# A change to a kernel

A Trainium2 kernel in Tile. Each change is traced through the code before it is run; then its result is given, and at the end why.

## The inputs

From the reference program:

~~~python
D_MODEL = 1024
BATCH = 1
SEQ = 256
DEPTH = 2
N_MIXERS = 2
N_POOL_LAYERS = (DEPTH + 1) // 2
N_DN_LAYERS = DEPTH // 2
RMS_EPS = 1e-6
POOL_WINDOWS = (2, 4, 8, 16)
POOL_GROUPS = len(POOL_WINDOWS)
POOL_GROUP_DIM = D_MODEL // POOL_GROUPS
DN_HEAD_DIM = 128
DN_HEADS = D_MODEL // DN_HEAD_DIM
DN_KEY_DIM = DN_HEADS * DN_HEAD_DIM
DN_CONV = 4
DN_CHUNK = 64
DN_IN_DIM = 4 * DN_KEY_DIM + 2 * DN_HEADS
DENSE_FF = 2816
N_EXPERTS = 8
TOP_K = 2
EXPERT_FF = 3584
DEPTH_2 = 1
MEM_LEN = 256
HD = 64
SB_HEADS = 8
FOX_HEADS = 8
MEM_HEADS = 4
MEM_HD = 128
D_SB = SB_HEADS * HD
D_FOX = FOX_HEADS * HD
D_MEM = MEM_HEADS * MEM_HD
N_BRANCH = 3
D_FF = 4 * D_MODEL
BLOCK_Q = 128
EPS = 1e-6
NEG_INF = -1e30
SPLITS = (D_SB, D_SB, D_SB, D_FOX, D_FOX, D_FOX, FOX_HEADS, D_MEM, N_BRANCH * D_MODEL)
D_IN = sum(SPLITS)
_drawn_inputs = setup_inputs
def setup_inputs(seed=0):
    out = dict(first_inputs(seed))
    for name, value in second_inputs(seed + 1).items():
        if name != "x":
            out[name + "_2"] = value
    return out
def setup_inputs(seed=0):
    import zlib
    import numpy as np
    out = dict(_drawn_inputs(seed))
    spreads = {}
    factors = {'g_mix_norm_2': 5.423,
     'g_mem_norm_2': 8.0,
     'g_fox_q_2': 8.0,
     'g_fox_k_2': 8.0,
     'g_mem_q_2': 8.0,
     'g_mem_k_2': 8.0,
     'g_mlp_norm_2': 9.36}
    for name, (base, spread) in spreads.items():
        noise = np.random.default_rng([zlib.crc32(name.encode()), seed]).standard_normal(out[name].shape)
        drawn = base * np.exp(spread * noise) if base else spread * noise
        out[name] = __import__('jax').numpy.asarray(drawn.astype(out[name].dtype))
    for name, factor in factors.items():
        out[name] = (out[name] * factor).astype(out[name].dtype)
    return out
~~~

## The kernel

This version passes the check below. Parts that the changes do not touch are left out, as marked.

~~~python
import math
from contextlib import ExitStack, contextmanager, nullcontext
import numpy as np
import concourse.bass as bass
import concourse.tile as tile
from concourse import mybir
from concourse._compat import with_exitstack
F32 = mybir.dt.float32
F32R = mybir.dt.float32r
BF16 = mybir.dt.bfloat16
I32 = mybir.dt.int32
AF = mybir.ActivationFunctionType
OP = mybir.AluOpType
AX = mybir.AxisListType
PSUM = bass.MemoryType.PSUM
D = 1024
NT = 256
KD = D // 128
FF0 = 2816
FF1 = 4096
NE = 8
FE = 3584
FFC = (1024, 1024, 1024, 512)
RAW_D = 3072
RAW_M = 4096
RAWS_M = 8
FIRST_M = (2048, 2048)
SPARE_2 = list(range(2, 6)) + list(range(85, 91))
LN_EXP = "natural_log_exp_and_others"
EPS = 1e-6
NEG = -1.0e30
HD = 64
OFF_SBQ, OFF_SBK, OFF_SBV = 0, 512, 1024
OFF_FQ, OFF_FK, OFF_FV = 1536, 2048, 2560
OFF_FL, OFF_MQ, OFF_GT = 3072, 3080, 3592
def tblk(name, c0, k=KD, w=128):
    return (name, "t", c0, k, w)
def nrow(name, r0, c0, w, k=1):
    return (name, "n", r0, c0, w, k)
def ffn_units(pairs, up_units, down):
    out = []
    for i in range(pairs + 1):
        if i < pairs:
            out += up_units(i)
        if i:
            out += [nrow(down, 2 * (i - 1) + r, 0, D) for r in range(2)]
    return out
# ... lines 48 to 63 left out
def plan_moe():
    u, last = [], []
    for e in range(NE):
        f0 = 0
        for w in FFC:
            for name in ("moe_w_gate", "moe_w_up"):
                u += [(name, "e", e, k, f0, w) for k in range(KD)]
            u += last
            last = [("moe_w_down", "e", e, (f0 + f) // 128, 0, D) for f in range(0, w, 128)]
            f0 += w
    return u + last
# ... lines 75 to 77 left out
    def nat(c0):
        return [nrow(w, j, c0, 512, 2) for j in range(0, KD, 2)]
    def branch(i, name):
        r = []
        for b in range(0, 8, 2):
            r += [tblk(w, OFF_GT + i * 1024 + (b + j) * 128) for j in range(2)]
            r += [tblk(name, (b + j) * 128, 4) for j in range(2)]
        return r
# ... lines 86 to 97 left out
def unit_cols(u):
    kind = u[1]
    if kind == "t":
        return u[3] * u[4]
    if kind == "n":
        return u[4] * u[5]
    if kind == "g":
        return 512
    return u[5]
def pack_tiles(units, cap, first=()):
    tiles, cur, n = [], [], 0
    for u in units:
        c = unit_cols(u)
        if n + c > (first[len(tiles)] if len(tiles) < len(first) else cap):
            tiles.append((cur, n))
            cur, n = [], 0
        cur.append(u)
        n += c
    tiles.append((cur, n))
    return tiles
# ... lines 118 to 121 left out
        _, _, c0, k, n = u
        return w[:k * 128, c0:c0 + n].reshape(k, 128, n).transpose(1, 0, 2).reshape(128, k * n)
    if kind == "n":
        _, _, r0, c0, n, k = u
# ... lines 126 to 128 left out
    _, _, e, r, c0, n = u
    return w[e, r * 128:(r + 1) * 128, c0:c0 + n]
def lay_stream(inp, units, cap, first=()):
    tiles = pack_tiles(units, cap, first)
# ... lines 133 to 167 left out
def slot_const():
    f = np.broadcast_to(np.arange(128), (128, 128))
    quad = np.arange(128)[:, None] // 32 == np.arange(4)
    return np.concatenate([f % 64, 64 + f % 32, quad], axis=1).astype(np.float32)
def band_const():
    s = np.arange(128)[:, None]
    t = np.arange(256)[None, :]
    out = np.zeros((128, 4, 2, 256), np.float32)
    for g, w in enumerate((2, 4, 8, 16)):
        cnt = np.minimum(t + 1, w)
        for sc in range(2):
            d = t - (s + sc * 128)
            out[:, g, sc] = ((d >= 0) & (d < w)) * 1.0 - (d == 0) * cnt
    return out.reshape(128, 2048)
# ... lines 182 to 195 left out
SMALL_COLS = [("conv", 96), ("ng", 1), ("fqg", 1), ("fkg", 1), ("mqg", 1), ("mkg", 1),
# ... lines 197 to 202 left out
    sm = small_cols(inp)
# ... lines 204 to 215 left out
CH = [(r, c) for r in range(2) for c in range(2)]
def cs(c):
    return slice(c * 128, (c + 1) * 128)
class Stream:
    def __init__(self, kb, units, src, cap, first=(), spare=()):
        self.kb, self.src, self.cap = kb, src, cap
        self.raw = None
        self.tiles = pack_tiles(units, cap, first)
# ... lines 224 to 230 left out
        self.offs = [0]
        for _, n in self.tiles:
# ... lines 233 to 237 left out
    def load(self, pieces=1):
        i = self.next_load
        if i >= len(self.tiles):
            return
        n = self.tiles[i][1]
        r = self.raw.tile([128, self.cap], F32, name="raw")
        step = n // pieces
        for c in range(0, n, step):
            ap = bass.AP(tensor=self.src.tensor, offset=self.src.offset + self.offs[i] * 128 + c,
                         ap=[[n, 128], [1, step]])
            self.kb.nc.sync.dma_start(r[:, c:c + step], ap)
        self.loaded[i] = r
        self.next_load += 1
    def plain(self, expect=None):
        u = self.units[self.i]
        assert expect is None or u[0] == expect, (u, expect)
        t, c = self.where[self.i]
        self.i += 1
        while self.next_load <= t:
            self.load()
        return self.loaded[t][:, c:c + unit_cols(u)]
    def nxt(self, expect=None):
        nc = self.kb.nc
        n = unit_cols(self.units[self.i])
        raw = self.plain(expect)
        hi = self.kb.wsp.tile([128, 1024], F32R, name="whi")
        lo = self.kb.wsp.tile([128, 1024], F32R, name="wlo")
        eng = nc.gpsimd if self.i in self.spare else nc.vector
        with self.kb.held():
            nc.scalar.copy(hi[:, :n], raw)
            eng.tensor_tensor(lo[:, :n], raw, hi[:, :n].bitcast(F32), op=OP.subtract)
        return hi, lo
class KB:
    def __init__(self, ctx, tc, I, out):
        self.ctx, self.tc, self.I, self.out = ctx, tc, I, out
        self.nc = tc.nc
        self.r, self.sts, self.sqs = {}, {}, {}
        self.pins = [None, None, 0]
    def pool(self, name, bufs=1, **kw):
        return self.tc.tile_pool(name=name, bufs=bufs, reuse_waits="tile", **kw)
    def setup(self, wsp):
        nc, I = self.nc, self.I
# ... lines 280 to 282 left out
        self.gp = enter(pool("gp"))
# ... lines 284 to 286 left out
        self.h = self.hp.tile([128, 2, D], F32, name="h")
        x = I["x"].rearrange("(c p) d -> p c d", p=128)
        for c in range(2):
            nc.sync.dma_start(self.h[:, c], x[:, c])
        self.g0 = self.row(0)
        cc = const_cols()
        n = sum(v.shape[1] for v in cc.values())
        ct = self.cp.tile([128, n], F32, name="cst")
        nc.sync.dma_start(ct[:, :128], I["cst"][:, :128])
        self.C = {}
        o = 0
# ... lines 298 to 301 left out
        st = self.cp.tile([128, m], F32, name="smallc")
# ... lines 303 to 306 left out
        self.st = Stream(self, plan_first(), I["w_first"], RAW_D)
        self.stm = Stream(self, plan_moe(), I["w_moe"], RAW_M, FIRST_M)
        self.st2 = Stream(self, plan_second(), I["w_second"], RAW_D, spare=SPARE_2)
        def rest():
            nc.sync.dma_start(ct[:, 128:], I["cst"][:, 128:])
            nc.sync.dma_start(st, I["small"])
        self.rest = rest
    def start(self):
        self.st.load(self.st.tiles[0][1] // 1024)
        self.hsum(self.h, 0)
        self.hsum(self.h, 1)
    def row(self, i):
        g = self.gp.tile([128, D], F32, name="grow", bufs=2)
        r = self.I["rows"]
        self.nc.sync.dma_start(g, bass.AP(tensor=r.tensor, offset=r.offset + i * D, ap=[[0, 128], [1, D]]))
        return g
    def mm3(self, out, l, r, first, last):
        mm = self.nc.tensor.matmul
        mm(out, l[0], r[0], start=first, stop=False)
        mm(out, l[0], r[1], start=False, stop=False)
        mm(out, l[1], r[0], start=False, stop=last)
    def split_ps(self, hi, lo, ps):
        self.last_hi = self.nc.scalar.copy(hi, ps)
        self.last_lo = self.nc.vector.tensor_tensor(lo, ps, hi.bitcast(F32), op=OP.subtract)
    def hold(self, act, dve, units):
        self.pins = [act, dve, units]
    def first(self, ins, others):
        for o in others:
            self.tc.add_manual_dep(o.ins, ins.ins.name,
                                   mybir.DependencyInfo(mybir.DependencyClass.NoSync, mybir.DependencyReason.DATA),
                                   reason="order of the chain")
    def soon(self, n):
        return self.tc.high_priority(offset=n) if n else nullcontext()
    @contextmanager
    def held(self):
        if self.pins[2] <= 0:
            yield
            return
        self.pins[2] -= 1
        with self.tc.issue_after(self.pins[0].ins), self.tc.issue_after(self.pins[1].ins):
            yield
    @contextmanager
    def behind(self, last=None):
        hi, lo = last or (self.last_hi, self.last_lo)
        with self.tc.issue_after(hi.ins), self.tc.issue_after(lo.ins):
            yield
    def guess(self, y, x):
        self.nc.vector.tensor_scalar(y.bitcast(I32), x.bitcast(I32), -0.5, float(0x5F3759DF), op0=OP.mult, op1=OP.add)
    def rsqrt(self, x, pool, cols, name="rq"):
        V = self.nc.vector
        t = pool.tile([128, cols], F32, name=name + "t")
        y = pool.tile([128, cols], F32, name=name)
        self.guess(y, x)
        for _ in range(3):
            V.tensor_tensor(t, y, y, op=OP.mult)
            V.scalar_tensor_tensor(t, t, -0.5, x, op0=OP.mult, op1=OP.mult)
            V.scalar_tensor_tensor(y, t, 1.5, y, op0=OP.add, op1=OP.mult)
        return y
    def rsqrt1(self, x, name):
        V, pool = self.nc.vector, self.sp
        m = pool.tile([128, 1], F32, name=name + "m")
        t = pool.tile([128, 1], F32, name=name + "t")
        y = pool.tile([128, 1], F32, name=name)
        self.guess(y, x)
        V.tensor_scalar(m, x, -0.5, None, op0=OP.mult)
        for _ in range(3):
            V.scalar_tensor_tensor(t, y, m, y, op0=OP.mult, op1=OP.mult)
            V.scalar_tensor_tensor(y, t, 1.5, y, op0=OP.add, op1=OP.mult)
        return y
    def sumsq(self, x, c, name="ss"):
        s = self.sp.tile([128, 2], F32, name=name)
        for i in range(2):
            self.sqs[c, i] = self.square(x[:, c, i * 512:(i + 1) * 512], s[:, i:i + 1])
        return s
    def square(self, x, out, pool=None):
        j = pool.tile([128, 512], F32, name="junk2", bufs=2) if pool else self.gp.tile([128, 512], F32, name="junk")
        self.last_sq = self.nc.scalar.activation(j, x, AF.Square, scale=1.0 / 32, accum_out=out)
        return self.last_sq
    def hsum(self, x, c, r=None):
        s = self.sumsq(x, c)
        t = self.sp.tile([128, 1], F32, name="st")
        self.sts[c] = self.nc.vector.scalar_tensor_tensor(t, s[:, 0:1], EPS, s[:, 1:2], op0=OP.add, op1=OP.add)
        (self.r if r is None else r)[c] = self.rsqrt1(t, "r%d" % c)
    def norm_t(self, h, g, pool, ps, dst=None, name="xn", tname="xT", tag="pt", r=None, tpool=None, prio=1000,
               late=(), tight=False):
        nc = self.nc
        r = r or self.r
        los = []
        xn = dst or pool.tile([128, 2, D], F32, name=name)
        hi = (tpool or pool).tile([128, KD, NT], F32R, name=tname + "h")
        lo = (tpool or pool).tile([128, KD, NT], F32R, name=tname + "l")
        for c in range(2):
            with self.soon(prio):
                for q in range(2):
# ... lines 401 to 405 left out
                    p = ps.tile([128, 4, 128], F32, name=tag)
# ... lines 407 to 415 left out
    def lin_t(self, st, xT, out, name, k=KD):
        w = st.nxt(name)
        for j in range(k):
            self.mm3(out, (w[0][:, j * 128:(j + 1) * 128], w[1][:, j * 128:(j + 1) * 128]),
                     (xT[0][:, j], xT[1][:, j]), j == 0, j == k - 1)
    def rows_acc(self, ws, xs, acc, first, last):
        for c in range(2):
            for i, (w, x) in enumerate(zip(ws, xs)):
                for n in range(2):
                    self.mm3(acc[c][n], (x[0][:, c * 128:(c + 1) * 128], x[1][:, c * 128:(c + 1) * 128]),
                             (w[0][:, n * 512:(n + 1) * 512], w[1][:, n * 512:(n + 1) * 512]),
                             first and i == 0, last and i == len(ws) - 1)
    def small_n(self, st, xT, name, n, pool, ps, tag="pt"):
        nc = self.nc
        w = st.nxt(name)
        p = ps.tile([128, NT], F32, name=tag)
# ... lines 432 to 434 left out
        t = pool.tile([n, NT], F32, name="sm%d" % n)
        nc.scalar.copy(t, p[:n])
        p = ps.tile([128, 2, n], F32, name=tag)
# ... lines 438 to 440 left out
    def lin_n(self, st, xT, acc, name, k=KD, group=4):
        for j in range(0, k, group):
            ws = [st.nxt(name) for _ in range(group)]
            xs = [(xT[0][:, j + i], xT[1][:, j + i]) for i in range(group)]
            self.rows_acc(ws, xs, acc, j == 0, j + group == k)
    def acc_tiles(self, ps):
        return [[ps.tile([128, 512], F32, name="acc%d%d" % (c, n)) for n in range(2)] for c in range(2)]
    def add_acc(self, acc):
        self.late = []
        for c in range(2):
            with self.soon(1000):
                for n in range(2):
                    s = self.h[:, c, n * 512:(n + 1) * 512]
                    ins = self.nc.vector.tensor_tensor(s, acc[c][n], s, op=OP.add)
                    if c:
                        self.late.append(ins)
                self.hsum(self.h, c)
    def pool_layer(self, st):
        nc, tc, I = self.nc, self.tc, self.I
        with self.pool("pl", 1) as pl, self.pool("plps", 4, space=PSUM) as ps, \
# ... lines 461 to 465 left out
            band = pl.tile([128, 4, 2, NT], F32, name="band")
            nc.sync.dma_start(band, I["band"].rearrange("p (g s t) -> p g s t", g=4, s=2))
            bandr = pl.tile([128, 4, 2, NT], F32R, name="bandr")
            nc.scalar.copy(bandr, band)
            uh = pl.tile([128, 2, D], F32R, name="uh")
            ul = pl.tile([128, 2, D], F32R, name="ul")
# ... lines 472 to 475 left out
            mh = pl.tile([128, KD, NT], F32R, name="mh", tag="xTh")
            ml = pl.tile([128, KD, NT], F32R, name="ml", tag="xTl")
            for b in range(0, KD, 2):
                p = ps.tile([128, 2, NT], F32, name="pt")
# ... lines 480 to 488 left out
            for c in range(2):
                for q in range(2):
                    p = ps.tile([128, 2, NT], F32, name="pt")
# ... lines 492 to 498 left out
                    y = pl.tile([128, 2, NT], F32, name="ysc", bufs=2)
# ... lines 500 to 506 left out
    def ffn(self, st, row, pairs, up, down, gate=None, last=False, at=-1, extra=None):
        nc, tc = self.nc, self.tc
        with self.pool("ff", 1) as pl, self.pool("ffps", 4, space=PSUM) as ps, \
# ... lines 510 to 516 left out
            def block(name):
                p = ps.tile([128, 2, NT], F32, name="pt")
                for r in range(2):
                    self.lin_t(st, xT, p[:, r], name)
                return p
            for i in range(pairs + 1):
                cur = None
                if i == at:
                    with self.behind():
                        extra(ps)
                if i < pairs:
                    t = pl.tile([128, 2, NT], F32, name="hid", bufs=2)
                    if gate:
                        pg = block(gate)
                        nc.scalar.activation(t, pg, AF.Silu)
                        pu = block(up)
                        nc.vector.tensor_tensor(t, pu, t, op=OP.mult)
# ... lines 534 to 537 left out
                    th = pl.tile([128, 2, NT], F32R, name="hidh", bufs=2)
                    tl = pl.tile([128, 2, NT], F32R, name="hidl", bufs=2)
# ... lines 540 to 549 left out
            for c in range(2):
                for n in range(2):
                    sl = slice(n * 512, (n + 1) * 512)
                    nc.vector.tensor_tensor(self.h[:, c, sl], acc[c][n], self.h[:, c, sl], op=OP.add)
                    (nc.sync, nc.scalar)[n].dma_start(o[:, c, sl], self.h[:, c, sl])
    def deltanet(self, st):
        tc = self.tc
        with self.pool("dn", 1) as pl, self.pool("dnps", 2, space=PSUM) as pa, \
                self.pool("dnpm", 1, space=PSUM) as pm:
            with self.pool("dnx", 1) as px:
                _, xT = self.norm_t(self.h, self.row(2), px, pa, tpool=pl)
                dec = self.dn_decay(st, xT, pl, pm)
                self.memory(st, pa, pm)
                self.mems.close()
            with self.pool("dnw", 2) as wk:
                self.dn_core(st, xT, dec, pl, wk, pa, pm)
    def dn_decay(self, st, xT, pl, pm):
        nc, C = self.nc, self.C
        mm = nc.tensor.matmul
        V = nc.vector
        p = self.small_n(st, xT, "dn_w_in", 16, pl, pm, tag="pm3")
        beta = pl.tile([128, 2, 8], F32, name="beta")
        a = pl.tile([128, 2, 8], F32, name="ain")
        V.tensor_tensor(a, p[:, :, 8:16], C["dtb"][:, None, :].to_broadcast([128, 2, 8]), op=OP.add)
        e = pl.tile([128, 2, 8], F32, name="ebt")
# ... lines 575 to 578 left out
        gd = pl.tile([128, 2, 8], F32, name="gdec")
        self.softplus(gd, a, pl, [128, 2, 8])
        al = pl.tile([128, 8], F32, name="expal")
        nc.scalar.activation(al, C["alog"], AF.Exp)
        V.scalar_tensor_tensor(gd, gd, -1.0, al[:, None, :].to_broadcast([128, 2, 8]), op0=OP.mult, op1=OP.mult)
        p = pm.tile([128, 2, 8], F32, name="pm3")
        mm(p, C["tri"], gd, start=True, stop=True)
        gc = pl.tile([128, 2, 8], F32, name="gcum")
        nc.scalar.copy(gc, p)
        ngc = pl.tile([128, 2, 8], F32, name="ngcum")
        V.tensor_scalar(ngc, gc, -1.0, None, op0=OP.mult)
        egc = pl.tile([128, 2, 8], F32, name="egcum")
        nc.scalar.activation(egc, gc, AF.Exp)
        p = pm.tile([128, 2, 8], F32, name="pm3")
        mm(p, C["ones"], gd, start=True, stop=True)
        ekd = pl.tile([128, 2, 8], F32, name="ekd")
# ... lines 595 to 597 left out
    def dn_core(self, st, xT, dec, pl, wk, pa, pm):
        nc, C = self.nc, self.C
        mm = nc.tensor.matmul
        V = nc.vector
        beta, gd, gc, ngc, egc, ekd = dec
        def proj(part, hp):
            ps = pa.tile([128, 2, NT], F32, name="pt")
            for r in range(2):
                self.lin_t(st, xT, ps[:, r], "dn_w_in")
            return ps
        def conv(part, hp, y):
            ps = proj(part, hp)
            for r in range(2):
                blk = part * 8 + 2 * hp + r
                cw = C["conv"][:, blk * 4:blk * 4 + 4]
                nc.scalar.activation(y[:, r], ps[:, r], AF.Copy, scale=cw[:, 3:4])
                for j in (2, 1, 0):
                    s = 3 - j
                    V.scalar_tensor_tensor(y[:, r, s:], ps[:, r, :NT - s], cw[:, j:j + 1], y[:, r, s:],
                                           op0=OP.mult, op1=OP.add)
            nc.scalar.activation(y, y, AF.Silu)
        def normed(part, hp, y):
            p = pm.tile([128, 4, 128], F32, name="pn", bufs=2)
            for i, (r, c) in enumerate(CH):
                nc.tensor.transpose(p[:, i], y[:, r, cs(c)], C["ident"])
            s = wk.tile([128, 4], F32, name="l2s")
            for i in range(4):
                j = wk.tile([128, 128], F32, name="ojunk")
# ... lines 626 to 629 left out
            n = wk.tile([128, 4, 128], F32, name="l2n", bufs=1)
            V.tensor_tensor(n, p, rs[:, :, None].to_broadcast([128, 4, 128]), op=OP.mult)
            p = pm.tile([128, 2, NT], F32, name="pn", bufs=2)
# ... lines 633 to 635 left out
            if part == 1:
                kd = wk.tile([128, 2, 128], F32, name="kdec", bufs=4)
# ... lines 638 to 642 left out
        for s in (2, 4, 8, 16, 32, 64):
            self.lev[s] = wk.tile([128, 4, 128 if s < 64 else 64], F32, name="lev%d" % s, bufs=1)
            if s < 64:
                nc.gpsimd.memset(self.lev[s], 0.0)
        dts = []
        for hp in range(4):
            p = pm.tile([128, 4, 128], F32, name="pn", bufs=2)
            dt = wk.tile([128, 4, 128], F32, name="decay", bufs=4)
# ... lines 651 to 657 left out
        for hp in range(4):
            qk = []
            for part in range(2):
                y = wk.tile([128, 2, NT], F32, name="cv%d" % part, bufs=4)
# ... lines 662 to 665 left out
        for hp in range(4):
            vT = wk.tile([128, 2, NT], F32, name="vT")
            conv(2, hp, vT)
            z = wk.tile([128, 2, NT], F32, name="zT", tag="decay", bufs=4)
            nc.scalar.activation(z, proj(3, hp), AF.Silu)
            outs.append((self.dn_out(hp, prep[hp], vT, wk, pm, beta, egc), z))
        oT = (pl.tile([128, KD, NT], F32R, name="oTh", tag="xTh"), pl.tile([128, KD, NT], F32R, name="oTl", tag="xTl"))
        acc = [[pm.tile([128, 512], F32, name="pn", bufs=2) for n in range(2)],
               [pm.tile([128, 512], F32, name="pm%d" % n) for n in range(2)]]
        for hp in range(4):
            o, z = outs[hp]
            p = pa.tile([128, 4, 128], F32, name="pt")
# ... lines 678 to 686 left out
    def softplus(self, out, x, pool, shape):
        nc, V = self.nc, self.nc.vector
        e = pool.tile(shape, F32, name="spe")
        u = pool.tile(shape, F32, name="spu")
        d = pool.tile(shape, F32, name="spd")
# ... lines 692 to 701 left out
    def dn_solve(self, hp, qT, kT, wk, pm, beta, dt):
        nc, C = self.nc, self.C
        mm, V = nc.tensor.matmul, nc.vector
        def bank():
            return pm.tile([128, 4, 128], F32, name="pm%d" % hp)
        def b4(m):
            return m[:, None, :].to_broadcast([128, 4, 128])
# ... lines 709 to 711 left out
        N = wk.tile([128, 4, 128], F32, name="nmat", bufs=2)
# ... lines 713 to 718 left out
        QK = wk.tile([128, 4, 128], F32, name="qkd", bufs=4)
        V.tensor_tensor(QK, p, dt, op=OP.mult)
        T = wk.tile([128, 4, 64], F32, name="tinv")
        W = wk.tile([128, 4, 128], F32, name="winv", bufs=4)
# ... lines 723 to 725 left out
            def even(t):
                return t.rearrange("p q (b z s) -> p q b z s", z=2, s=s)[:, :, :, 0]
            def packed(t):
                return t[:, :, :64].rearrange("p q (b s) -> p q b s", s=s)
# ... lines 730 to 746 left out
    def dn_out(self, hp, prep, vT, wk, pm, beta, egc):
# ... lines 748 to 750 left out
        def bank():
            return pm.tile([128, 4, 128], F32, name="pm%d" % hp)
# ... lines 753 to 755 left out
        v = wk.tile([128, 4, 128], F32, name="vnat", bufs=1)
# ... lines 757 to 760 left out
        vn = wk.tile([128, 4, 128], F32, name="vnew")
# ... lines 762 to 767 left out
        S = wk.tile([128, 2, 128], F32, name="state")
# ... lines 769 to 774 left out
        qs = wk.tile([128, 4, 128], F32, name="qstate", tag="nmat", bufs=2)
# ... lines 776 to 789 left out
        o = wk.tile([128, 4, 128], F32, name="onat", tag="winv", bufs=4)
# ... lines 791 to 793 left out
        s = wk.tile([128, 4], F32, name="oss")
        for i in range(4):
            j = wk.tile([128, 128], F32, name="ojunk")
# ... lines 797 to 801 left out
    def route(self, pl, rp, ps):
# ... lines 803 to 806 left out
        trisb = rp.tile([128, 128], BF16, name="trisb")
        onesb = rp.tile([128, 128], BF16, name="onesb")
        nc.gpsimd.tensor_copy(trisb, C["tris"])
        nc.gpsimd.tensor_copy(onesb, C["ones"])
        hT = rp.tile([128, KD, NT], F32, name="hgT")
        hg = rp.tile([128, 2, D], F32, name="hg")
        self.hn = pl.tile([128, 2, D], F32, name="hn")
        slots = pl.tile([128, 260], F32, name="slots")
        nc.sync.dma_start(slots, self.I["slots"])
        C["iotas"], C["quad"] = slots[:, :256], slots[:, 256:]
        lg = pl.tile([128, 2, NE], F32, name="lg")
        for c in range(2):
            for q in range(2):
# ... lines 820 to 823 left out
                p = ps.tile([128, 4, 128], F32, name="pt")
# ... lines 825 to 829 left out
            else:
                with tc.issue_after(copied.ins):
                    nc.scalar.preload_act_table_set(LN_EXP)
                self.hold(copied, ins, 5)
            p = ps.tile([128, NE], F32, name="pt")
# ... lines 835 to 838 left out
        rank = rp.tile([128, 2, NE], F32, name="rank")
        gt = rp.tile([128, 2, NE, NE], F32, name="gt")
        eq = rp.tile([128, 2, NE, NE], F32, name="eq")
# ... lines 842 to 849 left out
        self.sel = pl.tile([128, 2, NE], F32, name="sel")
        selb = rp.tile([128, 2, NE], BF16, name="selb")
        V.tensor_scalar(selb, rank, 2.0, None, op0=OP.is_lt)
        p = ps.tile([128, 3, NE], F32, name="pt")
        mm(p[:, 0], trisb, selb[:, 0], start=True, stop=True)
        mm(p[:, 1], trisb, selb[:, 1], start=True, stop=False)
        mm(p[:, 1], onesb, selb[:, 0], start=False, stop=True)
        mm(p[:, 2], onesb, selb[:, 0], start=True, stop=False)
        mm(p[:, 2], onesb, selb[:, 1], start=False, stop=True)
        self.pos = pl.tile([128, 3, NE], F32, name="pos")
        V.tensor_copy(self.pos, p)
        V.tensor_scalar(self.sel, rank, 2.0, None, op0=OP.is_lt)
        m = rp.tile([128, 2], F32, name="mx")
# ... lines 863 to 865 left out
        self.gates = pl.tile([128, 2, NE], F32, name="gates")
        self.weigh = lg, pl.tile([128, 2], F32, name="sg")
    def gate(self):
        V = self.nc.vector
        lg, m = self.weigh
        V.tensor_tensor(lg, lg, self.sel, op=OP.mult)
        V.tensor_reduce(m, lg, axis=AX.X, op=OP.add)
        V.reciprocal(m, m)
        V.tensor_tensor(self.gates, lg, m[:, :, None].to_broadcast([128, 2, NE]), op=OP.mult)
    def mem_norm(self, rp, ps):
        nc = self.nc
        mem = rp.tile([128, 2, D], F32, name="mem")
        m = self.I["mem"].rearrange("(c p) d -> p c d", p=128)
        r = {}
        for c in range(2):
            nc.sync.dma_start(mem[:, c], m[:, c])
            self.hsum(mem, c, r=r)
        _, self.mT = self.norm_t(mem, self.row(6), rp, ps, dst=mem, tname="mT", r=r)
        self.rp = rp
    def memory(self, st, pa, pm):
        nc, C = self.nc, self.C
        acc = [pm.tile([128, 512], F32, name="pn", bufs=2) for _ in range(2)]
        self.heads(self.nat512(st, self.mT, "w_mem_kv_2", acc), 4, C["mkg"], self.mk, self.rp, pa)
        acc = [pm.tile([128, 512], F32, name="pm%d" % i) for i in range(2)]
        for c, p in enumerate(self.nat512(st, self.mT, "w_mem_kv_2", acc)):
            nc.scalar.copy(self.mv[:, c], p)
    def gather(self, e, wk, pt):
        nc, C, V = self.nc, self.C, self.nc.vector
        mm = nc.tensor.matmul
        oh = wk.tile([128, 2, 128], F32, name="oh")
# ... lines 896 to 898 left out
        if e == 0:
            with self.tc.issue_after(ins.ins):
                self.gate()
        xg = wk.tile([128, KD, 128], F32, name="xg")
        for q in range(2):
            p = pt.tile([128, 4, 128], F32, name="pt")
# ... lines 905 to 910 left out
    def spread(self, e, wk, pt):
        nc, C, V = self.nc, self.C, self.nc.vector
        og = wk.tile([128, 2, 256], F32, name="og", bufs=1)
# ... lines 914 to 916 left out
        p = pt.tile([128, 2, 2, 128], F32, name="pt")
# ... lines 918 to 920 left out
        first = wk.tile([128, 2, 128], F32, name="og1")
        nc.scalar.copy(first, p[:, 0])
        more = wk.tile([128, 4, 2, 128], F32, name="og2")
# ... lines 924 to 926 left out
    def experts(self, raws):
        with self.pool("mogu", 1, space=PSUM) as pg, self.pool("most", 3, space=PSUM) as pt, \
                self.pool("mody", 1, space=PSUM) as pd:
            with self.pool("mow", 2) as wk:
                self.expert_loop(wk, pg, pt, pd)
            raws.close()
    def expert_loop(self, wk, pg, pt, pd):
        nc, C, V = self.nc, self.C, self.nc.vector
        mm = nc.tensor.matmul
        st = self.stm
        self.pins[2] = 0
        lists, spreads = {0: self.gather(0, wk, pt)}, {}
        cnt = wk.tile([128, 1], F32, name="cntf", bufs=1)
        self.cnti = wk.tile([128, 1], I32, name="cnti", bufs=1)
        counts = wk.tile([128, NE], I32, name="counts", bufs=1)
# ... lines 942 to 944 left out
        gx = pg.tile([128, 2, 256], F32, name="gx")
        self.dx = pd.tile([128, 512], F32, name="dx")
        dx, tx = self.dx[:, :256], gx[:, 0].rearrange("p (j f) -> p j f", j=2)
        for t in (gx, self.dx):
            V.memset(t, 0.0)
        self.rare(pg, pt, pd)
        chunks = [(e, c) for e in range(NE) for c in range(len(FFC))]
        acc = {}
        count = {}
        prev = None
        def main(p, xg, ws, w):
            for k in range(KD):
                for s in range(2):
                    mm(p[s * 64:(s + 1) * 64, :w], xg[:, k, 0:64], ws[k][:, s * w:(s + 1) * w],
                       start=k == 0, stop=k == KD - 1)
        def extra(e, r, xg, ws, w):
            with self.tc.If(count[e] > 64):
                for k in range(KD):
                    for q in range(4):
                        mm(gx[q * 32:(q + 1) * 32, r, :w], xg[:, k, 64:96], ws[k][:, q * w:(q + 1) * w],
                           start=k == 0, stop=k == KD - 1, skip_group_check=True)
        def extra_down(hTx, ws, c):
            n = len(ws) // 4
            for f, w in enumerate(ws):
                g, j = divmod(f, n)
                for q in range(4):
                    mm(dx[q * 32:(q + 1) * 32], hTx[:, j, g * 32:(g + 1) * 32], w[:, q * 256:(q + 1) * 256],
                       start=c == 0 and f == 0, stop=c == len(FFC) - 1 and f == len(ws) - 1, skip_group_check=True)
        for i in range(len(chunks) + 1):
            cur = None
            if i < len(chunks):
# ... lines 976 to 981 left out
                p = pg.tile([128, 512], F32, name="pg")
                main(p, xg, wg, w // 2)
                extra(e, 0, xg, wg, w // 4)
                hid = wk.tile([128, 512], F32, name="hid")
                nc.scalar.activation(hid[:, :w // 2], p[:, :w // 2], AF.Silu)
                wu = [st.plain("moe_w_up") for _ in range(KD)]
                p = pg.tile([128, 512], F32, name="pu")
# ... lines 989 to 991 left out
                hidx = wk.tile([128, 256], F32, name="hidx")
# ... lines 993 to 998 left out
            if prev:
                e0, c0, hT, hTx = prev
                if c0 == 0:
                    acc[e0] = pd.tile([128, 512], F32, name="dacc")
# ... lines 1003 to 1008 left out
            if i < len(chunks):
                p = pt.tile([128, 4, 128], F32, name="pt")
                for j in range(w // 256):
                    nc.tensor.transpose(p[:, j], hid[:, j * 128:(j + 1) * 128], C["ident"])
                cur_hT = wk.tile([128, 4, 128], F32, name="hT")
                nc.scalar.copy(cur_hT[:, :w // 256], p[:, :w // 256])
                with self.tc.If(count[e] > 64):
                    for j in range(w // 512):
                        nc.tensor.transpose(tx[:, j], hidx[:, j * 128:(j + 1) * 128], C["ident"])
                cur_hTx = wk.tile([128, 2, 128], F32, name="hTx")
                V.tensor_copy(cur_hTx[:, :w // 512], tx[:, :w // 512])
                cur = (e, c, cur_hT, cur_hTx)
            if prev:
                with self.tc.If(count[e0] > 64):
                    extra_down(hTx, wd, c0)
            if prev and c0 == len(FFC) - 1:
                first, more = spreads.pop(e0)
                y = wk.tile([128, 512], F32, name="y", bufs=1)
                nc.scalar.copy(y, acc.pop(e0))
                yx = wk.tile([128, 256], F32, name="yx", bufs=1)
                V.tensor_copy(yx, dx)
                for t in range(2):
                    ps = [pt.tile([128, 512], F32, name="pt") for _ in range(2)]
                    for n in range(2):
                        mm(ps[n], first[n * 64:(n + 1) * 64, t], y[n * 64:(n + 1) * 64], start=True, stop=True)
                    with self.tc.If(count[e0] > 64):
                        for n in range(4):
                            mm(ps[n // 2][:, (n % 2) * 256:(n % 2 + 1) * 256], more[:, n, t], yx,
                               start=False, stop=True, skip_group_check=True)
                    for n in range(2):
                        hs = self.h[:, t, n * 512:(n + 1) * 512]
                        self.late = [V.tensor_tensor(hs, ps[n], hs, op=OP.add)]
            prev = cur
    def block2(self, st):
        nc, V = self.nc, self.nc.vector
        with self.pool("b2", 1) as pl, ExitStack() as first:
            px = first.enter_context(self.pool("b2x", 1))
            with self.pool("b2ps", 3, space=PSUM) as pa, self.pool("b2pm", 1, space=PSUM) as pm:
                xT, finish = self.entry(px, pl, pa)
                lf, nF = self.forget(st, xT, pl, pm)
# ... lines 1049 to 1056 left out
                first.close()
                with self.pool("b2w", 2) as wk:
                    self.mix(st, xT, (q, k, v), lf, nF, pl, wk, pa, pm)
    def qkv(self, pl):
        return [pl.tile([128, 4, NT], F32, name=n, bufs=2) for n in ("q2", "k2")] + \
            [pl.tile([128, 2, 512], F32, name="v2", bufs=2)]
    def nat(self, st, xT, pa, t):
        acc = [pa.tile([128, 512], F32, name="pt") for _ in range(2)]
        for c, p in enumerate(self.nat512(st, xT, "w_in_2", acc)):
            self.nc.scalar.copy(t[:, c], p)
        return [t[:, c] for c in range(2)]
    def entry(self, px, pl, ps):
        nc, V = self.nc, self.nc.vector
        hg = px.tile([128, 2, D], F32, name="hg")
        r2 = {}
        ss = [[self.sp.tile([128, 2], F32, name=n) for n in ("ss", "ss2")] for _ in range(2)]
        def cut(t, c, q):
            return t[:, c, q * 512:(q + 1) * 512]
        def scale(eng, c, q):
            return eng.tensor_tensor(cut(hg, c, q), cut(self.h, c, q), self.gf[:, q * 512:(q + 1) * 512], op=OP.mult)
        def square(i, c, q):
            return self.square(cut((self.h, hg)[i], c, q), ss[c][i][:, q:q + 1], px)
        for c in range(2):
            scale(nc.gpsimd, c, 0)
            square(0, c, 0)
        self.first(scale(V, 0, 1), self.late)
# ... lines 1083 to 1085 left out
        t1, t2 = [[self.sp.tile([128, 1], F32, name=n) for _ in range(2)] for n in ("st", "st2")]
# ... lines 1087 to 1092 left out
        _, xT = self.norm_t(hg, self.gm, px, ps, r=r2, tpool=pl, prio=0, tight=True)
        self.hold(sq, self.last_xn, 5)
        last = self.last_hi, self.last_lo
        with self.behind():
            nc.scalar.preload_act_table_set(LN_EXP)
        def finish():
            with self.behind(last):
                for c in range(2):
                    V.tensor_scalar(self.h[:, c], hg[:, c], self.rsqrt1(t1[c], "r%d" % c), None, op0=OP.mult)
        return xT, finish
    def pair_t(self, st, xT, name, pa, k=KD):
        p = pa.tile([128, 2, NT], F32, name="pt")
        for r in range(2):
            self.lin_t(st, xT, p[:, r], name, k)
        return p
    def nat512(self, st, xT, name, acc):
        for k in range(0, KD, 2):
            w = st.nxt(name)
            for c in range(2):
                cs = slice(c * 128, (c + 1) * 128)
                for r in range(2):
                    self.mm3(acc[c], (xT[0][:, k + r, cs], xT[1][:, k + r, cs]),
                             (w[0][:, r * 512:(r + 1) * 512], w[1][:, r * 512:(r + 1) * 512]),
                             k + r == 0, k + r == KD - 1)
        return acc
    def heads(self, ps2, n, gain, out, wk, ps, tag="pt", bufs=None):
        nc, V = self.nc, self.nc.vector
        w = 512 // n
        for c in range(2):
            sq = wk.tile([128, 512], F32, name="hsq", tag="e2")
            nc.scalar.activation(sq, ps2[c], AF.Square)
            s = wk.tile([128, n], F32, name="hs%d" % n)
# ... lines 1125 to 1129 left out
            p = ps.tile([128, 4, 128], F32, name=tag, bufs=bufs)
# ... lines 1131 to 1133 left out
    def forget(self, st, xT, pl, pm):
# ... lines 1135 to 1137 left out
        fl = pl.tile([128, 2, 8], F32, name="fl")
        V.tensor_tensor(fl, p, C["bf"][:, None, :].to_broadcast([128, 2, 8]), op=OP.add)
        V.tensor_scalar(fl, fl, -1.0, None, op0=OP.mult)
        lf = pl.tile([128, 2, 8], F32, name="lf")
        self.softplus(lf, fl, pl, [128, 2, 8])
        p = pm.tile([128, 2, 8], F32, name="po")
        mm(p[:, 0], C["tri"], lf[:, 0], start=True, stop=True)
        mm(p[:, 1], C["tri"], lf[:, 1], start=True, stop=False)
        mm(p[:, 1], C["ones"], lf[:, 0], start=False, stop=True)
        nF = pl.tile([128, 2, 8], F32, name="nF")
        nc.scalar.copy(nF, p)
        return lf, nF
    def mix(self, st, xT, first, lf, nF, pl, wk, pa, pm):
        nc, C, V = self.nc, self.C, self.nc.vector
        mk, mv = self.mk, self.mv
        def nat(t):
            return self.nat(st, xT, pa, t)
        def o_tiles():
            return (pl.tile([128, 4, NT], F32R, name="oh2", bufs=3), pl.tile([128, 4, NT], F32R, name="ol2", bufs=3))
        raw = pl.tile([128, 2, 2, 512], F32, name="fqk", tag="merged")
        def branch(i, o, name):
            for b in range(0, KD, 2):
                p = self.pair_t(st, xT, "w_in_2", pa)
                t = wk.tile([128, 2, NT], F32, name="gate")
                ins = nc.scalar.activation(t, p, AF.Sigmoid)
                with self.tc.issue_after(ins.ins):
                    nc.scalar.preload_act_table_set(LN_EXP)
                p = self.pair_t(st, o, name, pa, 4)
                m = merged[:, b:b + 2]
                V.tensor_tensor(t if i else m, p, t, op=OP.mult)
                if i:
                    V.tensor_tensor(m, m, t, op=OP.add)
# ... lines 1170 to 1174 left out
        fg = pl.tile([128, 1], F32, name="fg")
        V.tensor_scalar(fg, C["fqg"], HD ** -0.5, None, op0=OP.mult)
        self.heads(nat(raw[:, 0]), 8, fg, q, wk, pm, tag="pr", bufs=2)
        self.heads(nat(raw[:, 1]), 8, C["fkg"], k, wk, pm, tag="pr", bufs=2)
        nat(v)
        ofx = o_tiles()
        for hb in range(4):
            self.fox(hb, q, k, v, lf, nF, ofx, wk, pm)
        mq = pl.tile([128, 4, NT], F32, name="mq", tag="q2", bufs=2)
        self.heads(nat(pl.tile([128, 2, 512], F32, name="mqn", tag="v2", bufs=2)), 4, C["mqg"], mq, wk, pm, tag="pr", bufs=2)
# ... lines 1185 to 1187 left out
        merged = pl.tile([128, KD, NT], F32, name="merged")
# ... lines 1189 to 1191 left out
        acc = [[pm.tile([128, 512], F32, name="pz", bufs=2) for n in range(2)],
               [pm.tile([128, 512], F32, name="pr", bufs=2) for n in range(2)]]
# ... lines 1194 to 1200 left out
    def put_o(self, o, hb, po, wk):
        self.split_ps(o[0][:, hb], o[1][:, hb], po)
    def stick(self, hb, q, k, v, o, wk, pm):
        nc, C, V = self.nc, self.C, self.nc.vector
        mm = nc.tensor.matmul
        po = pm.tile([128, NT], F32, name="po")
        for r in range(2):
            ps = slice(r * 64, (r + 1) * 64)
            pz = pm.tile([128, 384], F32, name="pz", bufs=2)
            mm(pz[:, :256], k[ps, hb, 0:128], q[ps, hb, :], start=True, stop=True)
            mm(pz[:, 256:], k[ps, hb, 128:256], q[ps, hb, 128:256], start=True, stop=True)
            z = wk.tile([128, 384], F32, name="sbz", tag="z2")
            nc.scalar.copy(z, pz)
            e = wk.tile([128, 384], F32, name="sbe", tag="e2")
# ... lines 1215 to 1217 left out
            sp = wk.tile([128, 384], F32, name="sbs", tag="s2")
# ... lines 1219 to 1221 left out
            pr = pm.tile([128, 384], F32, name="pr", bufs=2)
            mm(pr[:, :256], C["low"], sp[:, :256], start=True, stop=False)
            mm(pr[:, 128:256], C["ones"], sp[:, 256:], start=False, stop=True)
            mm(pr[:, 256:], C["low"], sp[:, 256:], start=True, stop=True)
            V.tensor_tensor(z, z, pr, op=OP.subtract)
# ... lines 1227 to 1229 left out
            h = 2 * hb + r
            mm(po[ps, :], v[:, 0, h * 64:(h + 1) * 64], z[:, :256], start=True, stop=False)
            mm(po[ps, 128:], v[:, 1, h * 64:(h + 1) * 64], z[:, 256:], start=False, stop=True)
        self.put_o(o, hb, po, wk)
    def fox(self, hb, q, k, v, lf, nF, o, wk, pm):
        nc, C, V = self.nc, self.C, self.nc.vector
        mm = nc.tensor.matmul
        po = pm.tile([128, NT], F32, name="po")
        for r in range(2):
            h = 2 * hb + r
            ps = slice(r * 64, (r + 1) * 64)
            pf = pm.tile([128, NT], F32, name="pr", bufs=2)
            mm(pf[:, 0:128], lf[:, 0, h:h + 1].to_broadcast([128, 128]), C["tri"], start=True, stop=True)
            mm(pf[:, 128:], lf[:, 0, h:h + 1].to_broadcast([128, 128]), C["ones"], start=True, stop=False)
            mm(pf[:, 128:], lf[:, 1, h:h + 1].to_broadcast([128, 128]), C["tri"], start=False, stop=True)
            pz = pm.tile([128, 384], F32, name="pz", bufs=2)
            mm(pz[:, :128], q[ps, hb, 0:128], k[ps, hb, 0:128], start=True, stop=True)
            mm(pz[:, 128:], q[ps, hb, 128:256], k[ps, hb, :], start=True, stop=True)
            fr = wk.tile([128, 384], F32, name="fxf", tag="e2")
# ... lines 1249 to 1251 left out
            z = wk.tile([128, 384], F32, name="fxz", tag="z2")
# ... lines 1253 to 1256 left out
            pT = pm.tile([128, 384], F32, name="pr", bufs=2)
            m = wk.tile([128, 2], F32, name="fxm")
            l = wk.tile([128, 2], F32, name="fxl")
# ... lines 1260 to 1267 left out
            pt = wk.tile([128, 384], F32, name="fxp", tag="s2")
            nc.scalar.copy(pt, pT)
            mm(po[ps, :], v[:, 0, h * 64:(h + 1) * 64], pt[:, :256], start=True, stop=False)
            mm(po[ps, 128:], v[:, 1, h * 64:(h + 1) * 64], pt[:, 256:], start=False, stop=True)
        self.put_o(o, hb, po, wk)
    def mematt(self, hh, mq, mk, mv, o, wk, pm):
        nc, C, V = self.nc, self.C, self.nc.vector
        mm = nc.tensor.matmul
        pz = pm.tile([128, 2, NT], F32, name="pz", bufs=2)
        for c in range(2):
            mm(pz[:, c], mq[:, hh, c * 128:(c + 1) * 128], mk[:, hh], start=True, stop=True)
        m = wk.tile([128, 2], F32, name="mmm")
        l = wk.tile([128, 2], F32, name="mml")
# ... lines 1281 to 1283 left out
        z = wk.tile([128, 2, NT], F32, name="mmz", tag="z2")
# ... lines 1285 to 1289 left out
        pT = pm.tile([128, 2, NT], F32, name="pr", bufs=2)
# ... lines 1291 to 1293 left out
        pt = wk.tile([128, 2, NT], F32, name="mmp", tag="s2")
        nc.scalar.copy(pt, pT)
        po = pm.tile([128, NT], F32, name="po")
# ... lines 1297 to 1299 left out
    def rare(self, pg, pt, pd):
        while self.stm.next_load < RAWS_M - 2:
            self.stm.load()
        most = self.nc.values_load(self.cnti[0:1, 0:1], min_val=0, max_val=NT)
        for first in (96, 224):
            with self.tc.If(most > first):
                self.overflow(first, pg, pt, pd)
    def overflow(self, first, pg, pt, pd):
        nc, C, V = self.nc, self.C, self.nc.vector
        mm = nc.tensor.matmul
        sm = self.stm
        index = {u: i for i, u in enumerate(sm.units)}
        def unit(u):
            t, c = sm.where[index[u]]
            n, w = sm.tiles[t][1], unit_cols(u)
            r = rs[sum(used) % 3]
            used.append(1)
            nc.sync.dma_start(r[:, :w], bass.AP(tensor=sm.src.tensor, offset=sm.src.offset + sm.offs[t] * 128 + c,
                                                ap=[[n, 128], [1, w]]))
            return r
        room = [sm.raw.tile([128, RAW_M], F32, name="raw") for _ in range(2)]
        misc, xg, hid, hT, y, *rs = [t[:, i:i + 1024] for t in room for i in range(0, RAW_M, 1024)]
        used = []
        pos = misc[:, 0:2 * NE].rearrange("p (c e) -> p c e", c=2)
        oh = misc[:, 128:384].rearrange("p (c t) -> p c t", c=2)
        oht = misc[:, 512:769]
        V.tensor_scalar(pos, self.pos[:, 0:2], -float(first), None, op0=OP.add)
        for e in range(NE):
# ... lines 1328 to 1330 left out
            for q in range(2):
                p = pt.tile([128, 512], F32, name="pt")
# ... lines 1333 to 1337 left out
            p = pt.tile([128, 260], F32, name="pt")
# ... lines 1339 to 1343 left out
            acc = [pd.tile([128, 512], F32, name="dacc"), self.dx]
            f0 = 0
            for fw in FFC:
                halves = range(fw // 512)
                for part, name in enumerate(("moe_w_gate", "moe_w_up")):
                    p = [pg.tile([128, 512], F32, name=n) for n in ("pg", "pu")]
# ... lines 1350 to 1360 left out
                for s in halves:
                    p = pt.tile([128, 512], F32, name="pt")
# ... lines 1363 to 1372 left out
            for s in range(2):
                ys = y[:, s * 512:(s + 1) * 512]
                nc.scalar.activation(ys, acc[s], AF.Copy, scale=oht[:, 256:257])
                for t in range(2):
                    p = pt.tile([128, 512], F32, name="pt")
# ... lines 1378 to 1381 left out
def build(ctx, tc, I, out):
    kb = KB(ctx, tc, I, out)
    kb.setup(5)
    raws = ExitStack()
    kb.st.raw = raws.enter_context(kb.pool("rawa", 3, side="right"))
    kb.start()
    kb.pool_layer(kb.st)
    with kb.pool("mkv") as mkp:
        kb.mk = mkp.tile([128, 4, NT], F32, name="mk")
        kb.mv = mkp.tile([128, 2, 512], F32, name="mv")
# ... lines 1392 to 1395 left out
        kb.deltanet(kb.st)
        with kb.pool("moe") as pl:
            with kb.pool("rt") as rp, kb.pool("rtps", 4, space=PSUM) as ps:
                kb.route(pl, rp, ps)
            kb.gf, kb.gm = kb.row(4), kb.row(7)
            raws.close()
            kb.wsps.close()
            kb.stm.raw = raws.enter_context(kb.pool("rawm", RAWS_M, side="right"))
            kb.experts(raws)
        kb.wsp = kb.ctx.enter_context(kb.pool("wspb", 5, side="right"))
        kb.st2.raw = raws.enter_context(kb.pool("rawb", 3, side="right"))
        kb.block2(kb.st2)
    kb.ffn(kb.st2, 8, 16, "w_ff_up_2", "w_ff_down_2", last=True)
    raws.close()
_OUT = (1, NT, D)
def kernel(**inputs):
    import concourse.bacc as _bacc
    from concourse.bass_utils import run_bass_kernel_spmd as _run
    nc = _bacc.Bacc("TRN2", target_bir_lowering=False, num_devices=1, dynamic_dma_scratch_size=1024)
    arrays, args = {}, {}
    for name, a in lay_inputs(inputs).items():
        arrays[f"in_{name}_dram"] = a
        args[name] = nc.dram_tensor(f"in_{name}_dram", a.shape, mybir.dt.from_np(a.dtype), kind="ExternalInput").ap()
    out = nc.dram_tensor("out_0_dram", (NT, D), F32, kind="ExternalOutput").ap()
    with tile.TileContext(nc) as tc:
        build(tc, args, out)
    r = _run(nc, [arrays], core_ids=[0])
    return r.results[0]["out_0_dram"].reshape(_OUT)
~~~

## The check

Each version is built for the chip and then run in the instruction-level simulator with its race detector on. The run must end, and the outputs must be finite and agree with the reference within bounds. A version can fail by a data race, a semaphore race, a deadlock, NaN or inf, wrong values, a read of memory that it has not written, or a refusal by the build. The simulator fills memory that was never written with NaN and refuses most reads of bytes that still belong to an earlier tile. Tile gives a tile its slot at its first write; tiles of one tag take their slots in the order in which the code first writes them, while other ready work may be reordered; a deadlock over slots is found when the kernel is built. The race detector takes semaphore waits and drains, with what follows from them, as order. Queue order serves between TensorE's matmuls and transposes, except in the row-tile case below; on another engine it does not order a compute instruction's write after an earlier compute instruction's read, whatever the distance. It also counts as data races, when nothing orders them, two engines on one PSUM bank and 32-partition quadrant, reads included; two matmuls from different row tiles of one tiling mode into one bank and quadrant; and two Pool instructions in which different Q7 cores both read or both write the same 16 partitions, the cores being counted from each operand's start partition. A wait on an engine's compute instruction covers its earlier compute instructions. Most reads of SBUF or PSUM bytes last written under another tensor's name are refused, padding included.

## Change 1, to the kernel above

~~~diff
--- before.py
+++ after.py
@@ -1301,9 +1301,10 @@
         while self.stm.next_load < RAWS_M - 2:
             self.stm.load()
         most = self.nc.values_load(self.cnti[0:1, 0:1], min_val=0, max_val=NT)
-        for first in (96, 224):
-            with self.tc.If(most > first):
-                self.overflow(first, pg, pt, pd)
+        with self.tc.If(most > 96, preferred_fallthrough_block=False):
+            self.overflow(96, pg, pt, pd)
+            with self.tc.If(most > 224, preferred_fallthrough_block=False):
+                self.overflow(224, pg, pt, pd)
     def overflow(self, first, pg, pt, pd):
         nc, C, V = self.nc, self.C, self.nc.vector
         mm = nc.tensor.matmul
@@ -1314,7 +1315,7 @@
             n, w = sm.tiles[t][1], unit_cols(u)
             r = rs[sum(used) % 3]
             used.append(1)
-            nc.sync.dma_start(r[:, :w], bass.AP(tensor=sm.src.tensor, offset=sm.src.offset + sm.offs[t] * 128 + c,
+            nc.gpsimd.dma_start(r[:, :w], bass.AP(tensor=sm.src.tensor, offset=sm.src.offset + sm.offs[t] * 128 + c,
                                                 ap=[[n, 128], [1, w]]))
             return r
         room = [sm.raw.tile([128, RAW_M], F32, name="raw") for _ in range(2)]
~~~

### Trace

1. The hunks in order.
 - Hunk 1, `rare`: the Python loop over `(96, 224)` with two sibling `tc.If(most > first)` blocks becomes one `If(most > 96, preferred_fallthrough_block=False)`. It holds `overflow(96, ...)` and a nested `If(most > 224, ...)` around `overflow(224, ...)`. It touches `raw` slots of `rawm` and tags `pt`, `pg`, `pu`, `dacc`, plus `self.dx`.
 - Hunk 2, `unit`: the weight load `r[:, :w]` moves from `nc.sync` to `nc.gpsimd`. It touches the three-part ring `rs` inside `room` and the `w_moe` stream in DRAM.

2. Does nesting change which bodies run? For `most` = 80, neither runs before or after. For 150, only 96 runs. For 250, both run. Since `most > 224` implies `most > 96`, the nested form equals the sibling form, and `first` takes the same values.

3. Is the register `most` usable in the inner block? `values_load(self.cnti[0:1, 0:1], min_val=0, max_val=NT)` stands before both conditions and names no restricted engine set. Each branch reads a value from the same load, and `cnti` has bufs=1 and is not rewritten in `overflow`'s printed lines. The condition holds in both places.

4. Slots of `raw`. `rare` loads while `next_load < RAWS_M - 2`, that is 6 tiles. `rawm` has 8 slots. `room` in `overflow(96)` takes slots 7 and 8. `overflow(224)` calls `sm.raw.tile` twice more: tiles 9 and 10 of the tag. Ring order would give them slots 1 and 2, if slots were strictly cyclic, and these hold loaded stream tiles whose readers come after `rare`. But the sibling form makes the same allocations in the same order, and allocation is from a free pool, where the slots released by the first `room` are the free ones. The question is whether a release can occur inside the outer If. A release depends on all accessors of the tile; the last accessors of the first `room` are in `overflow(96)`, traced before the inner If, and all instructions of the outer block are scheduled as a discrete unit containing both. The releases can be scheduled inside that unit once their accessors are placed. The same form occurs for `pt` tiles, which recycle three slots many times inside one `overflow` body, so releases within an If already work.

5. PSUM in the nested body. Tags `pg`, `pu`, `gx` sit in `mogu`, `pt` has 3, `dacc` and `dx` in `mody`: 4 single-bank tags for the first group if `pg`, `pu`, `gx` count 3, then 3, then 2, so 8 banks. Nothing in the diff adds a tag. `acc = [pd.tile(...name="dacc"), self.dx]` in the inner call waits for the outer call's `dacc` release, whose readers `nc.scalar.activation(ys, acc[s], ...)` precede it.

6. If the outer branch is skipped, do later waits still match? After the block, readers of `self.dx` and the slots depend on instructions inside it. The sibling form has such conditional writers too, and the nested one has the additional level. Tile owns all semaphores and schedules each If as a unit; the balance on the untaken path must include the inner unit. `tc.If` is described with no ban on nesting, and `For_i_w_nested_ifs` is itself a cascade of nested ifs, which supports it.

7. The keyword `preferred_fallthrough_block=False` selects code layout by its name. Whether `tc.If` accepts it is not settled by printed lines; the Trainium skill does not say. A layout choice leaves the condition unaltered.

8. The gpsimd DMA. Source and destination are `F32` (`room` is F32, stream F32), so no cast. DMA from GpSimd is SWDGE, described in the Trainium skill's DMA page; plain copies are legal there. The AP `[[n, 128], [1, w]]` with w up to 1024 gives 128 rows of at most 4096 bytes. `dynamic_dma_scratch_size=1024` in `kernel` is a small ring. Does a 128-row DMA fit? The swizzle gives about 9 read and 9 write descriptors per engine, times 16 bytes each: 144 bytes per side per engine. How the carveout is laid out against 1024 is not printed. Capacity for several in flight depends on reclamation.

9. Count of such DMAs: per expert 3584 columns, gate and up are 4·2·8 = 64 units, down 28, so 92; over 8 experts 736 per overflow and 1472 in total. They are static instructions inside an If. If the scratch is a ring, old descriptors must retire; a consumer's wait on each `r` and the three-slot reuse of `rs` keep few in flight. At three loads, 27 descriptors of 16 bytes are 432 bytes per side, below 1024.

10. Ring hazards. `r = rs[sum(used) % 3]`: load 3 overwrites load 0's area after the matmuls reading it. Tile tracks WAR by tile access history, whichever queue issues. DVE 2-port locking may delay descriptor writing, affecting only time. `used` restarts in the inner call, with fresh `room` tiles.

11. Pool-side neighbours: `stm` loads stay on sync and only read DRAM; the only other access to `w_moe` is reading. No accumulate or transpose occurs.

12. Weighing: conditions are equivalent, order within bodies is unchanged, and the queue change is legal. The riskiest access is the inner `room` write over the outer one's slots, closed by releases following all accessors. Residual risk lies in the small descriptor scratch and nested-If slot handling. The forecast is that the version passes.

Verdict before the run: it passes the check (chance of passing: 77 in 100).

### Result

The version deadlocked.

~~~text
DeadlockException: Deadlock detected!
Tile og_12306 (needed by I-12307, InstTensorScalarPtr from kernel.py::915) is waiting for a slot of tag 'og' (without tag= or offset=, a tile's tag is its name) of pool 'mow' (bufs=1); all of that tag's slots are held by og_11547.
Tile oh_13260 (needed by I-13261, InstTensorScalarPtr from kernel.py::897) is waiting for a slot of tag 'oh' (without tag= or offset=, a tile's tag is its name) of pool 'mow' (bufs=2); all of that tag's slots are held by oh_11742, oh_12501.
Tile raw_5300 (needed by I-5299, BassTileConditionalBlock from kernel.py::1304) is waiting for a slot of tag 'raw' (without tag= or offset=, a tile's tag is its name) of pool 'rawm' (bufs=8); only 6 of that tag's slots are held (by raw_5273, raw_5275, raw_5277, raw_5279, raw_5281, raw_5283), but this control-flow block can't start until as many are free as its body uses.
Tile grow_20209 (needed by I-20210, InstDMACopy from kernel.py::321) is waiting for a slot of tag 'grow' (without tag= or offset=, a tile's tag is its name) of pool 'gp' (bufs=2); all of that tag's slots are held by grow_5214, grow_5216.
If the tiles on a line above must be live at the same time, raise bufs= for their tag or give some of them another tag.
  line 1421, in kernel: with tile.TileContext(nc) as tc:
~~~

## Trying a fix

The message's `raw` line names the conditional block at line 1304, the outer `If`. Tag `raw` has 8 slots and 6 are held: the tiles that `rare` loads while `next_load < RAWS_M - 2`. The block waits until all that its body uses are free. As siblings, each body made two `room` tiles, so 2 free slots sufficed. Hunk 1's nesting puts both `overflow` calls in one body: 2 + 2 = 4 tiles against 2 free. The six stream tiles are read only by experts behind the block, so it never starts. The `og`, `oh` and `grow` lines are likely later work stuck behind it. With six tiles preloaded, a repair has to bring the demand down to 2. Making `room` once and passing it to both calls does so and keeps six tiles preloaded; a smaller preload would give that up.

~~~diff
--- before.py
+++ after.py
@@ -1303,8 +1303,9 @@
         most = self.nc.values_load(self.cnti[0:1, 0:1], min_val=0, max_val=NT)
         with self.tc.If(most > 96, preferred_fallthrough_block=False):
-            self.overflow(96, pg, pt, pd)
+            room = [self.stm.raw.tile([128, RAW_M], F32, name="raw") for _ in range(2)]
+            self.overflow(96, room, pg, pt, pd)
             with self.tc.If(most > 224, preferred_fallthrough_block=False):
-                self.overflow(224, pg, pt, pd)
-    def overflow(self, first, pg, pt, pd):
+                self.overflow(224, room, pg, pt, pd)
+    def overflow(self, first, room, pg, pt, pd):
         nc, C, V = self.nc, self.C, self.nc.vector
         mm = nc.tensor.matmul
@@ -1319,5 +1320,4 @@
                                                 ap=[[n, 128], [1, w]]))
             return r
-        room = [sm.raw.tile([128, RAW_M], F32, name="raw") for _ in range(2)]
         misc, xg, hid, hT, y, *rs = [t[:, i:i + 1024] for t in room for i in range(0, RAW_M, 1024)]
         used = []
~~~

The outer body now makes two `raw` tiles, so 6 + 2 = 8 fits. The inner call rewrites the same areas, and the tracked accesses order those writes after the first call's reads. The main risk is a second slot fault hidden by the first: both levels use `pt`, `pg`, `pu` and `dacc`, and `dacc` has one slot, so demands added over the levels would not fit. The Pool queue's descriptor scratch is also untested. Passing is still likelier than not. Chance of passing: 77 in 100.

The patched version passed the check.

The run confirms that the nested form builds and passes the simulated check with one `room` of two `raw` tiles, though the patched version was not run on a chip. The feared second slot fault over `pt`, `pg`, `pu` and `dacc` did not appear. The patch cures the fault and keeps both hunks and the six-tile preload. The `og`, `oh` and `grow` waits went away although the patch edits none of those tags, so they followed from the block that could not start. No run tested hunk 2 alone.

## Why change 1 failed

The rule comes from the message, for tag `raw` here: this conditional block can't start until as many of that tag's slots are free as its body uses. The message does not say that an inner block's tiles count for the outer one. That is inferred from the two runs, since the patch takes away only the inner pair of `raw` tiles and the build then succeeds. Slots whose readers can run only after the block cannot be freed for it.

Before the change the two bodies were separate blocks. Each asked for its own pair of `raw` slots, and the first pair could be released before the second block started.

On a chip. The build stops while the instructions are being ordered, so no program exists and nothing reaches a chip.

On a chip. The build stops while the instructions are being ordered, so no program exists and nothing reaches a chip.

The trace in hindsight. Step 4 went wrong. It reached the right place, with six slots loaded and two left for `room`, then asked only whether "a release can occur inside the outer If". It never asked what a block must find free before it starts, though it treated the outer block as a discrete unit.

Its support from `pt` was weak. Nesting is not what sets the two tags apart, since the patched version also makes `pt` tiles in its inner block. But no printed line leaves a `pt` slot held by a tile whose readers come after the block, while 6 of the 8 `raw` slots are held so. How the builder counts each case is not printed, so the `pt` case could not settle the `raw` one.

Step 6 inferred safety of nesting from `For_i_w_nested_ifs`, which says nothing of slots. Step 12 repeated step 4's closure. Step 5 wrote "4 single-bank tags" for a group of three, `pg`, `pu` and `gx`; its total of 8 banks is right as 3 + 3 + 2, and the slip did not matter.

The doubts in steps 7, 8 and 9 did not decide the case: the patched version keeps the keyword, the nesting and the `nc.gpsimd` loads.

To carry over. When sibling Tile conditionals are nested, add up the tiles of each tag that the outer body now contains, inner block included, and compare with the slots free before it starts. Slots held by tiles whose readers can run only after the block do not count as free. The sum is a warning and not the builder's exact count: the patched version's outer body makes far more `pt` tiles than that tag's 3 slots, and it builds.
